# A change to a kernel

A Trainium2 kernel in raw Bass. Each change is traced through the code before it is run; then its result is given, and at the end why.

## The inputs

From the reference program:

~~~python
D_MODEL = 2048
BATCH = 1
SEQ = 256
DEPTH = 1
MIX_WIDTH = D_MODEL
RWKV_WIDTH = MIX_WIDTH // 2
RWKV_HEAD = 64
RWKV_HEADS = RWKV_WIDTH // RWKV_HEAD
DECAY_LORA = 64
AAA_LORA = 64
GATE_LORA = 160
RWKV_LN_EPS = 64e-5
ATT_WIDTH = MIX_WIDTH - RWKV_WIDTH
ATT_HEAD = 128
ATT_HEADS = ATT_WIDTH // ATT_HEAD
ATT_KV_HEADS = 2
IDX_HEADS = 16
IDX_HEAD = 64
TOPK_MAX = 256
Q_BLOCK = 128
ROPE_THETA = 500000.0
N_MEM = 256
CROSS_HEADS = 4
CROSS_HEAD = 128
D_FF = 4 * D_MODEL
NORM_EPS = 1e-5
RWKV_SPLITS = (RWKV_WIDTH, RWKV_WIDTH, RWKV_WIDTH, DECAY_LORA, AAA_LORA, GATE_LORA)
ATT_SPLITS = (ATT_WIDTH, ATT_KV_HEADS * ATT_HEAD, ATT_KV_HEADS * ATT_HEAD,
              IDX_HEADS * IDX_HEAD, IDX_HEAD, IDX_HEADS)
RWKV_COLS = sum(RWKV_SPLITS)
ATT_COLS = sum(ATT_SPLITS)
IN_COLS = RWKV_COLS + ATT_COLS
GRID_W = 64
CTX_LEN = 256
N_MIXERS = 3
N_MOD = 6
EPS = 1e-6
NEG_INF = -1e30
D_FF_2 = 5632
FFN_CONV = 3
CHUNK = 128
A_WIDTH = 2 * D_MODEL
A_GROUPS = 16
NA_HEADS = 16
def setup_inputs(seed=0):
    out = dict(first_inputs(seed))
    for name, value in second_inputs(seed + 1).items():
        if name != "x":
            out[name + "_2"] = value
    return out
def setup_inputs(seed=0):
    import zlib
    import numpy as np
    out = dict(_drawn_inputs(seed))
    spreads = {}
    factors = {'a0': 3.11,
     'k_k': 3.615,
     'lnx_w': 5.928,
     'lnx_b': 6.297,
     'norm_cross': 8.0,
     'norm_mem': 8.0,
     'norm_mlp': 7.546,
     'ffn_conv_b_2': 5.219}
    for name, (base, spread) in spreads.items():
        noise = np.random.default_rng([zlib.crc32(name.encode()), seed]).standard_normal(out[name].shape)
        drawn = base * np.exp(spread * noise) if base else spread * noise
        out[name] = jnp.asarray(drawn.astype(out[name].dtype))
    for name, factor in factors.items():
        out[name] = (out[name] * factor).astype(out[name].dtype)
    return out
~~~

## The kernel

This version passes the check below. Parts that the changes do not touch are left out, as marked.

~~~python
from contextlib import ExitStack
import numpy as np
import concourse.bass as bass
from concourse import mybir
F32 = mybir.dt.float32
F32R = mybir.dt.float32r
I32 = mybir.dt.int32
U8 = mybir.dt.uint8
ALU = mybir.AluOpType
ACT = mybir.ActivationFunctionType
AX_X = mybir.AxisListType.X
P = 128
T = 256
D = 2048
DC = D // P
# ... lines 16 to 32 left out
COL = {}
_n = 0
for _name, _w in [("spare", 24), ("norm_mix", DC), ("norm_cross", DC), ("norm_mem", DC), ("norm_mlp", DC), ("norm_final", DC),
                  ("norm_g0", DC), ("norm_g1", DC), ("final_g", DC), ("c", DC), ("ada_b", 96), ("g_v", AWC),
                  ("conv", FF2C * 8), ("mu", 27), ("w0", RWT), ("a0", RWT), ("k_k", RWT), ("k_a", RWT),
                  ("r_k", RWT), ("lnx_w", RWT), ("lnx_b", RWT), ("inv_freq", 2), ("i64", CH),
                  ("omu", 27)]:
    COL[_name] = _n
    _n += _w
NPAR = _n
NT = 48
# ... lines 44 to 49 stand in the diff
class Steps:
    def __init__(self, sems, names):
        self.sems, self.names, self.next = sems, names.split(), [0] * len(sems)
    def wait(self, eng, g, i, name):
        eng.wait_ge(self.sems[g], len(self.names) * i + self.names.index(name) + 1)
    def done(self, ins, g, name):
        assert self.names[self.next[g]] == name, (self.names[self.next[g]], name)
        self.next[g] = (self.next[g] + 1) % len(self.names)
        ins.then_inc(self.sems[g], 1)
def make_mixers(nc, at, sem, A, K, e):
    proj, par, col, one, ps, ident, act_in = (e[x] for x in "proj par col one ps ident act_in".split())
# ... lines 61 to 129 left out
    def steps(name, names):
        return Steps([sem(f"{name}{g}") for g in lanes], names)
# ... lines 132 to 150 left out
    ID = Steps([sem("index_d")], "r0u r0t r0q r1u r1t r1q ki1 ki2 ki3 wi z r2u r2t r2q " + scored(0) + "r3u r3t r3q " +
               scored(1, 2) + "q0u q0t q0q " + scored(3) + "q1u q1t q1q " + scored(4, 5) + "q2u q2t q2q " + scored(6) +
               "q3u q3t q3q " + scored(7) + "k0u k0t k0q")
    IA = Steps([sem("index_a")], "s0 s1 s2 s3 rl0 rl1 rl2 rl3 rl4 rl5 rl6 rl7 vt")
    IT = Steps([sem("index_t")], "wt h0 h1 h2 h3 h4 h5 h6 h7 vt")
    JD = Steps([sem("sel_d")], "cp " + " ".join(f"m{r}{b} r{r}{b}" for r in range(8) for b in range(2)) + " eq bi")
    JP = Steps([sem("sel_p")], "c0 c1 d0 d1")
    softmax = lambda k: f"sm{k} ma{k} mb{k} ng{k} "
    HD = Steps([sem("att_d")], "".join(softmax(k) for k in range(4)) + "rc0 rc1 rc2 rc3 " + "".join(
        (softmax(k + 4) if k < 4 else "") + (f"rc{k + 3} " if 1 <= k < 5 else "") + f"lo{k} " for k in range(8)))
    HA = Steps([sem("att_a")], "".join(f"ea{k} eb{k} " for k in range(4)) + "pc0 pc1 h0 " + "".join(
        (f"ea{k + 2} eb{k + 2} " if k < 6 else "") + (f"pc{k} " if k < 8 else "") + f"h{k - 1} " for k in range(2, 9)))
    HT = Steps([sem("att_t")], "s0 s1 s2 s3 s4 s5 s6 s7 pt0 " + "".join((f"pt{k + 1} " if k < 7 else "") + f"o{k} " for k in range(8)))
    HP = Steps([sem("att_p")], " ".join(f"na{k} nb{k}" for k in range(8)))
    RWKV_ALL = len(YD.names) * 4
    def sync(sp):
        for g in lanes:
            sp.wait_ge(YD.sems[g], RWKV_ALL)
    def loads(act):
# ... lines 170 to 187 left out
    def early_swaps(sp, stream):
        stream(0, 16)
        sp.wait_ge(rt_zero, 3)
        sp.wait_ge(e["evac_done"], 8 + 4)
        for a in (0, CH):
            sp.dma_start(kd[a:a + CH, 0, :], proj[0:CH, T_KI, 1:TW]).then_inc(kd_in, 16)
            for to, fr in ((0, 8), (8, 0)):
                sp.dma_start(kd[a + to:a + to + 8, 1, :], proj[fr:fr + 8, T_KI, 1:TW]).then_inc(kd_in, 16)
        stream(16, 28)
        sp.wait_ge(e["evac_done"], 8 + 8)
        swap_rows(sp, "r0", T_QI)
        swap_rows(sp, "r1", T_QI + 2)
    def gpsimd(pool):
# ... lines 201 to 218 left out
        evacuated = lambda n: pool.wait_ge(e["evac_done"], 8 + 4 * n)
# ... lines 220 to 222 left out
        for q in range(4):
            link(pool.tensor_scalar(ang, tp[:, 2, :], col("inv_freq", q // 2), None, ALU.mult))
# ... lines 225 to 252 left out
        for k in range(8):
            HD.wait(pool, 0, 0, f"rc{k}")
            for b, name in enumerate("ab"):
# ... lines 256 to 263 left out
    def spread_bank(i, g):
# ... lines 265 to 267 left out
    def squares_k_a(act, i):
        for g in lanes:
# ... lines 270 to 272 left out
            PA.done(act.activation(kq[i][g][:, :], tiles(n)[1], ACT.Square, scale=col("k_k", n)), g, "kq")
    def gate_a(act, i):
        for g in lanes:
            PT.wait(act, g, i, "g")
            PA.done(act.activation(gg[2 * (i % 2) + g][:, :], bank(i, g, "g")[:, T:2 * T], ACT.Copy), g, "gg")
# ... lines 278 to 282 left out
    def sigmoids_a(act, i):
        for g in lanes:
            n = 2 * i + g
            PT.wait(act, g, i, "wa")
            PA.done(act.activation(sg[i][g][:, :], bank(i, 0, "wa")[:, g * T:(g + 1) * T], ACT.Sigmoid, bias=col("w0", n)), g, "sg")
            PA.done(act.activation(aa[i][g][:, :], bank(i, 1, "wa")[:, g * T:(g + 1) * T], ACT.Sigmoid, bias=col("a0", n)), g, "aa")
    def key_gain_a(act, i):
        for g in lanes:
            n = 2 * i + g
            PA.wait(act, g, i, "aa")
            PA.done(act.activation(am[i][g][:, :], aa[i][g][:, :], ACT.Identity, scale=col("k_a", n), bias=omka[:, n:n + 1]),
                    g, "am")
    def decays_a(act, i):
        for g in lanes:
            q = 2 * (i % 2) + g
            PD.wait(act, g, i, "cs")
            PA.done(act.activation(e1[q][:, :, 1:CH + 1], chunks(cs[i][g][:, :]), ACT.Exp, scale=-C_HALF), g, "e1")
            PA.done(act.activation(e2[i][g][:, :], cs[i][g][:, :], ACT.Exp, scale=C_HALF), g, "e2")
    def turned_a(act, i):
        for g in lanes:
            PT.wait(act, g, i, "tr")
            PA.done(act.activation(aw[i][g][:, :, :, 0:CH], by_head(bank(i, g, "tr")[:, 0:T]), ACT.Copy), g, "ta")
            PA.done(act.activation(tm[i][g][:, 0, :, :], bank(i, g, "tr")[:, T:2 * T].rearrange("p (a b) -> p a b", a=2),
                                   ACT.Copy), g, "tb")
            PA.done(act.activation(tm[i][g][:, 1:3, :, :], bank(i, g, "tv").rearrange("p (a b c) -> p a b c", a=2, b=2),
                                   ACT.Copy), g, "tc")
    def scalar(act, split_first):
# ... lines 310 to 312 left out
        def unit(i):
            for g in lanes:
                CA.done(act.activation(xx[g][:, :, :, :].rearrange("p a b c -> p (a b) c"),
                                       i64.unsqueeze(1).to_broadcast([P, 8, CH]), ACT.Copy), g, "ey")
        def applied_v(i):
            for g in lanes:
                CT.wait(act, g, i, "w")
                CA.done(act.activation(aw[i][g][:, :, :, CH:P], ps[:, 4 * g + 2, 0:T].rearrange("p (h b f) -> p h b f", h=2, b=2),
                                       ACT.Copy), g, "zw")
        def product(i, lv):
            for g in lanes:
                CT.wait(act, g, i, f"p{lv}")
                CA.done(act.activation(pp[g][:, :, :], ps[:, 4 * g, 0:T].rearrange("p (a b) -> p a b", a=4), ACT.Copy),
                        g, f"c{lv}")
        def applied(i):
            for g in lanes:
                CT.wait(act, g, i, "au")
                CA.done(act.activation(pa[g][:, :, :, :], ps[:, 4 * g, :].rearrange("p (a b c) -> p a b c", a=2, b=2),
                                       ACT.Copy), g, "ac")
            for g in lanes:
                CD.wait(act, g, i, "r2")
                CA.done(act.activation(swap(y1[g][:, :]), ps[:, 4 * g + 1:4 * g + 3, P:T].rearrange("p c (b t) -> p c b t", b=2),
                                       ACT.Copy), g, "y1")
# ... lines 336 to 342 left out
        def high(i):
            for g in lanes:
                for z in lanes:
                    YD.wait(act, z, i, "yg")
                YA.done(act.activation(act_in[:, 2 * i + g, 0:T], yq[g][:, :], ACT.Copy), g, "hi")
        def exponentials(k):
            HD.wait(act, 0, 0, f"ng{k}")
            for b in range(2):
                v = sm[k][:, 0:P] if b == 0 else sm[k][:, P:384]
                HA.done(act.activation(v, v, ACT.Exp, bias=sx_[:, k, b:b + 1], accum_out=sx_[:, k, 2 + b:3 + b]),
                        0, f"e{'ab'[b]}{k}")
# ... lines 354 to 389 left out
        def turned_copy(k):
# ... lines 391 to 393 left out
            HA.done(act.activation(pt[k % 2][:, :, :], ps[:, 4 * (k % 2) + 1, 0:384].rearrange("p (a b) -> p a b", a=3),
                                   ACT.Copy), 0, f"pc{k}")
        def head(k):
            HT.wait(act, 0, 0, f"o{k}")
            HA.done(act.activation(act_in[:, 8 + k, 0:T], ps[:, 4 * (k % 2), 0:T], ACT.Copy), 0, f"h{k}")
# ... lines 399 to 402 left out
        for g in lanes:
            act.wait_ge(YD.sems[g], RWKV_ALL)
# ... lines 405 to 414 left out
    def index_scalar(act, n):
# ... lines 416 to 429 left out
        if n == 70:
            ID.wait(act, 0, 0, "k0q")
            act.wait_ge(e["sh_done"], MIXED.index(T_K + 1) + 1)
# ... lines 433 to 445 left out
        if n == 63:
            IT.wait(act, 0, 0, "vt")
            IA.done(act.activation(proj[:, T_VA:T_VA + 2, 1:TW], ps[:, 1, :].rearrange("p (a b) -> p a b", a=2), ACT.Copy),
# ... lines 449 to 452 left out
    def index_vector(dve, n):
# ... lines 454 to 499 left out
        if n == 72:
            dve.wait_ge(mk_in, 32)
            dve.tensor_scalar(omka, col("k_a", 0, RWT), -1.0, 1.0, ALU.mult, ALU.add).then_inc(pre_d, 1)
# ... lines 503 to 513 left out
        if n == 88:
            dve.wait_ge(e["sh_done"], MIXED.index(T_R + 1) + 1)
            bonus_d(dve, 0)
        if n == 94:
            dve.wait_ge(e["sh_done"], MIXED.index(T_V + 1) + 1)
# ... lines 519 to 541 left out
    def index_tensor(pe, g, s):
# ... lines 543 to 550 left out
        evacuated = lambda n: pe.wait_ge(e["evac_done"], 8 + 4 * n)
# ... lines 552 to 633 left out
    def key_d(dve, i):
        for g in lanes:
            n = 2 * i + g
            PT.wait(dve, g, i, "rb")
            pd(dve, i, g, "kk", dve.scalar_tensor_tensor(kk[i][g][:, :], tiles(n)[1], col("k_k", n), bank(i, g, "rb")[:, 0:T],
# ... lines 639 to 643 left out
    def bonus_d(dve, i):
        for g in lanes:
# ... lines 646 to 648 left out
            pd(dve, i, g, "bp", dve.scalar_tensor_tensor(bp[i][g][:, :], tiles(n)[0], col("r_k", n), tb[i][g][:, 1, :],
# ... lines 650 to 671 left out
    def vector(dve, split_first):
# ... lines 673 to 745 left out
        def normed(i):
            for g in lanes:
# ... lines 748 to 750 left out
                yd_(i, g, "yn", dve.scalar_tensor_tensor(y, y, col("lnx_w", n), spread_bank(i, g), ALU.mult, ALU.mult), True)
                yd_(i, g, "yo", dve.scalar_tensor_tensor(y, y, col("lnx_b", n), bo[q][:, :], ALU.add, ALU.add), True)
# ... lines 753 to 770 left out
        def reciprocal(k):
            HA.wait(dve, 0, 0, f"eb{k}")
            hd_(f"rc{k}", dve.reciprocal(sx_[:, k, 2:4], sx_[:, k, 2:4]))
# ... lines 774 to 894 left out
    def tensor(pe):
# ... lines 896 to 898 left out
        def chunk_products(i):
            for g in lanes:
# ... lines 901 to 904 left out
                if i == 0 and g:
                    pe.wait_ge(e["evac_done"], e["p_done"])
# ... lines 907 to 1026 left out
        def inverse(i):
            for g in lanes:
                YD.wait(pe, g, i, "vi")
                YT.done(spread(pe, spread_bank(i, g), rv[g][:, 4:8]), g, "vb")
# ... lines 1031 to 1042 left out
        def turned_p(k):
            HP.wait(pe, 0, 0, f"nb{k}")
# ... lines 1045 to 1113 left out
    return dict(sync=sync, early_swaps=early_swaps, gpsimd=gpsimd, scalar=scalar, vector=vector, tensor=tensor, loads=loads,
                late_loads=late_loads, lora_act=lora_act, index_scalar=index_scalar,
                index_vector=index_vector, index_tensor=index_tensor, lo=HD.sems[0], lo_all=len(HD.names))
def schedule(loop, iters, lens, split, evac, primed=0, ahead=None, aside=None, tail_first=False, early=None, first=None):
    S, R = sum(lens), RING + 1
# ... lines 1119 to 1171 left out
class Lin:
    def __init__(self, n0, g0, lens, iters):
        self.n0, self.g0, self.lens, self.iters, self.S = n0, g0, lens, iters, sum(lens)
# ... lines 1175 to 1178 left out
    def group(self, i, g):
        return self.g0 + i * len(self.lens) + g
    def tile(self, i, g, t):
        return 4 * self.group(i, g) + t
    def bank(self, g, t):
        return 4 * ((self.g0 + g) % 2) + t
def build(nc, A, out):
# ... lines 1186 to 1188 left out
    def sems(names):
        return [sem(x) for x in names.split()]
# ... lines 1191 to 1200 left out
    O_RAW, O_HI, O_LO, O_XN, O_ACT, O_P = 16 * K, 32 * K, 48 * K, 64 * K, 96 * K, 128 * K
    O_KV = O_P + (NT * TW * 4 + 31) // 32 * 32
    O_ADA = O_KV + 8 * K
    O_PAR = O_ADA + 8 * K
    O_TMP = O_PAR + (NPAR * 4 + 31) // 32 * 32
    h = at("h", [P, DC, T], 0)
# ... lines 1207 to 1209 left out
    xn = at("xn", [P, DC, 2 * T], O_XN, F32R)
    act_in = at("act_in", [P, DC, 2 * T], O_ACT, F32R)
# ... lines 1212 to 1218 left out
    rstd = at("rstd", [P, T], O_TMP + 9 * K)
    ident = at("ident", [P, P], O_TMP + 10 * K)
    ones = at("ones", [P, P], O_TMP + 10 * K + 512)
    mod = at("mod", [P, 96 + 2 * DC], O_TMP + 11 * K)
    zero = at("zero", [P, 1], O_TMP + 11 * K + 576)
    gq = at("gq", [P, 2, DC], O_TMP + 11 * K + 608)
    memx = at("memx", [P, DC, T], O_KV)
# ... lines 1226 to 1230 left out
    sx = at("sx", [P, 4, 2, T], O_P + 8 * K)
    pxt = at("pxt", [P, 2, 4, P], O_P + 44 * K)
    stx = at("stx", [P, 4, 4], O_PAR + 4 * (COL["spare"]))
# ... lines 1234 to 1245 left out
    nfg = at("nfg", [P, DC], O_TMP + 11 * K + 928)
# ... lines 1247 to 1250 left out
    fin = at("fin", [P, DC, T], O_P + 16 * K)
    ps = ctx.enter_context(nc.psum_tensor("ps", [P, 8, 512], F32))
    def col(name, j=0, n=1):
        c = COL[name] + j
        return par[:, bass.ds(c, n)] if not isinstance(c, int) else par[:, c:c + n]
    def one(x):
        return x.rearrange("p a c -> p (a c)")
    L, n, g = {}, 0, 0
    for name, it, lens in [("w_in", 6, [8, 8]), ("mix_out", 1, [8] * 4), ("kv", 1, [8, 8]), ("q", 1, [8]),
                           ("o", 1, [2] * 4), ("mlp", 4, [8] * 8), ("a_v", 4, [8, 8]), ("a_uo", 2, [8] * 8),
                           ("ffn", 2, [8] * 12), ("ffn_tail", 1, [8] * 6 + [6] * 4)]:
        L[name] = Lin(n, g, lens, it)
# ... lines 1263 to 1266 left out
    AHEAD = {"mix_out": "kv", "kv": "q", "q": "o", "o": "mlp", "mlp": "a_v", "a_v": "a_uo", "a_uo": "ffn",
             "ffn": "ffn_tail"}
    FED = ("w_in", "mlp", "a_v", "ffn")
# ... lines 1270 to 1273 left out
    w_landed = [sem(f"w_landed{r}") for r in range(RING)]
    x_in = [sem(f"x_in{q}") for q in range(4)]
    ada_landed = [sem(f"ada_landed{r}") for r in range(4)]
    hi_done, lo_done, slot_used, tile_done, hl_done, evac_done = sems(
        "hi_done lo_done slot_used tile_done hl_done evac_done")
    ada_sum, mod_done, c_in, c_done, gq_done, r_kept = sems("ada_sum mod_done c_in c_done gq_done r_kept")
    par_in, const_in, mem_in, mix_in, out_in = sems("par_in const_in mem_in mix_in out_in")
    sq_done, ss_done, stat_done, rt_done, rs_done, rstd_done = sems(
# ... lines 1282 to 1289 stand in the diff
    NORM = {nm: k for k, nm in enumerate(["mix", "mem", "cross", "mlp", "final", "g0", "g1", "out"])}
    SQ, k = {}, 0
    for nm, c in [("mix", 16), ("mem", 16), ("cross", 16), ("mlp", 16), ("final", 28), ("g1", 16),
                  ("out", 16)]:
        SQ[nm] = (k, k + c)
        k += c
    XP = {nm: 16 * k for k, nm in enumerate(["mix", "mem", "cross", "mlp", "g0", "g1"])}
    HS = {"mix_out": (0, "cross"), "mlp": (16, "final"), "a_uo": (80, "g1"),
          "ffn": (112, "out"), "ffn_tail": (144, "out")}
    SQ_AT = {"mix_out": SQ["cross"][0], "o": SQ["mlp"][0], "mlp": SQ["final"][0], "a_uo": SQ["g1"][0],
             "ffn": SQ["out"][0], "ffn_tail": SQ["out"][0]}
    stat_bank = {nm: L[ph].bank(0, 0) for nm, ph in [("mix", "w_in"),
                                                     ("mlp", "mlp"), ("final", "a_v"), ("g0", "a_v"),
                                                     ("g1", "ffn")]}
    stat_bank["mem"], stat_bank["cross"] = L["mix_out"].bank(0, 1), L["kv"].bank(1, 0)
    stat_bank["out"] = L["ffn_tail"].bank(10, 0)
    SPREADS = ["mix", "mlp", "g0", "g1", "out"]
    spread_bank = {nm: 4 - 4 * (stat_bank[nm] // 4) + 1 for nm in SPREADS}
    stat_bank["mlp"] = L["mlp"].bank(1, 0)
    spread_bank["mlp"] = stat_bank["mlp"] + 2
# ... lines 1310 to 1312 left out
    AI = {"mlp": 0, "a_uo": 64, "ffn": 96, "ffn_tail": 128}
# ... lines 1314 to 1320 left out
    mixer = make_mixers(nc, at, sem, A, K, dict(O_HI=O_HI, O_ACT=O_ACT, O_KV=O_KV, proj=proj, par=par,
                                                col=col, one=one, ps=ps, ident=ident, act_in=act_in,
                                                evac_done=evac_done, apart=apart, preload=preload, memx=memx, mem_in=mem_in, par_in=par_in,
                                                O_HL=O_TMP, O_RAW=O_RAW, O_ADA=O_ADA, xn_ready=xn_ready, sh_done=sh_done,
                                                p_done=8 + 4 * 12))
    norm_after = {"mlp": L["mlp"].g0, "final": L["a_v"].g0,
                  "g0": L["a_v"].g0, "g1": L["ffn"].g0, "out": L["ffn_tail"].g0 + 10}
    FT = {"ffn": 0, "ffn_tail": 64}
    FC = {"ffn": 0, "ffn_tail": 32}
    def tile_wait(eng, lin, i, g, t):
        if t < 3:
# ... lines 1332 to 1343 stand in the diff
                XD.wait(act, 0, 0, f"ng{k}")
                for b in range(2):
                    XA.done(act.activation(sx[:, k, b, :], sx[:, k, b, :], ACT.Exp,
                                           bias=stx[:, k, b:b + 1], accum_out=stx[:, k, 2 + b:3 + b]), 0, f"e{k}{b}")
            if 1 <= k <= 4:
                q = k - 1
                XT.wait(act, 0, 0, f"pt{q}")
                if q >= 2:
# ... lines 1352 to 1357 stand in the diff
                q = k - 2
                XT.wait(act, 0, 0, f"o{q}")
                XA.done(act.activation(act_in[:, q, 0:T], ps[:, 6 + q % 2, 0:T], ACT.Copy), 0, f"h{q}")
# ... lines 1361 to 1367 stand in the diff
                XD.done(dve.tensor_scalar(sx[:, k, :, :], ps[:, k, :].rearrange("p (a b) -> p a b", a=2),
                                          ATT_SCALE, None, ALU.mult), 0, f"sm{k}")
                XD.wait(dve, 0, 0, f"sm{k}")
                XD.done(dve.tensor_reduce(stx[:, k, 0:2], sx[:, k, :, :], AX_X, ALU.max), 0, f"mx{k}")
                XD.wait(dve, 0, 0, f"mx{k}")
                XD.done(dve.tensor_scalar(stx[:, k, 0:2], stx[:, k, 0:2], -1.0, None, ALU.mult), 0, f"ng{k}")
            if 1 <= k <= 4:
                q = k - 1
# ... lines 1376 to 1386 stand in the diff
                XD.done(dve.tensor_tensor(act_in[:, q, T:2 * T], ps[:, 6 + q % 2, 0:T],
# ... lines 1388 to 1400 stand in the diff
                for m in range(2):
                    ins = pe.transpose(ps[:, 4 + k % 2, (2 * m + b) * P:(2 * m + b + 1) * P], sx[:, k, b, m * P:(m + 1) * P],
                                       ident[:, :])
            XT.done(ins, 0, f"pt{k}")
        turned(0)
        for k in range(4):
            if k < 3:
                turned(k + 1)
            XA.wait(pe, 0, 0, f"pc{k}")
            if k >= 2:
                XD.wait(pe, 0, 0, f"lo{k - 2}")
# ... lines 1412 to 1415 left out
    v_summed, v_root, v_scaled, w_scaled, mixed, shaped = sems("v_summed v_root v_scaled w_scaled mixed shaped")
# ... lines 1417 to 1420 left out
    def rstd_scalar(act):
        preload(act, ACT.Sqrt)
        act.wait_ge(v_summed, 2)
        act.activation(avs[:, 2, :], avs[:, 1, :], ACT.Sqrt, scale=-2.0).then_inc(v_root, 1)
        act.wait_ge(v_summed, 6)
        act.wait_ge(mix_in, 32)
        for k in range(4):
            w = slice(4 * k, 4 * k + 4)
            act.activation(wsr[0][:, w, :], wst[:, w, :], ACT.Copy, scale=avs[:, 3, 0:1]).then_inc(w_scaled, 1)
# ... lines 1430 to 1448 left out
    def shape(dve, k):
        for gr in range(4 * k, 4 * k + 4):
            dve.wait_ge(mixed, gr + 1)
            for q in range(2):
                dve.scalar_tensor_tensor(
                    vmix[:, 2 * gr + q, :].rearrange("p (n t) -> p n t", n=2),
                    ps[:, mix_bank(k) + gr % 4, q * T:(q + 1) * T].rearrange("p (n t) -> p n t", n=2),
                    col("g_v", 2 * gr + q), bsb[:, gr:gr + 1, :].to_broadcast([P, 2, P]), ALU.mult, ALU.add)\
                   .then_inc(shaped, 1)
    def mixing(pe, g, s):
# ... lines 1459 to 1462 left out
        k = MIX_AT.index((g, s))
        pe.wait_ge(w_scaled, k + 1)
        pe.wait_ge(v_scaled, k + 1)
        pe.wait_ge(evac_done, 8 + 4 * (uo.g0 + g))
# ... lines 1467 to 1474 left out
    def _(sp):
        for q in range(4):
            sp.dma_start(h[:, 4 * q:4 * q + 4, :], A["xT"][:, 4 * q:4 * q + 4, :]).then_inc(x_in[q], 16)
        def load(n, r):
            sp.wait_ge(lo_done, n + 1)
            sp.dma_start(raw[:, r, :], A["stream"][bass.ds(n, 1), :, :].rearrange("a p c -> (a p) c"))\
              .then_inc(w_landed[r], 16)
        def load_ada(m, r):
            sp.wait_ge(ada_sum, m + 1)
            sp.dma_start(ada_land[r], A["ada"][bass.ds(m, 1), :, :].rearrange("a p c -> (a p) c"))\
              .then_inc(ada_landed[r], 16)
        def stream(n0, n1):
            with sp.Fori(0, (n1 - n0) // 4) as q:
# ... lines 1488 to 1490 left out
        mixer["early_swaps"](sp, stream)
        stream(28, first)
        mixer["sync"](sp)
        for r in range(RING):
            load(first + r, r)
        sp.wait_ge(mixer["lo"], mixer["lo_all"])
        def stream_with_ada(n0, m0, count):
            with sp.Fori(0, (count - 4) // 4) as q:
# ... lines 1499 to 1504 left out
                load(n0 + 2 * count - 4 + r, r)
        mlp, a_v, uo = L["mlp"], L["a_v"], L["a_uo"]
        stream(first + 4, mlp.n0 + 4)
        stream_with_ada(mlp.n0, 0, ADA_MLP)
        stream(a_v.n0, a_v.n0 + 4)
        stream_with_ada(a_v.n0, ADA_MLP, ADA_V)
        stream(uo.n0, uo.n0 + 68)
# ... lines 1512 to 1520 stand in the diff
        pool.memset(proj[:, :, 0:1], 0.0).then_inc(cols_zero, 1)
        pool.memset(zero[:, :], 0.0).then_inc(cols_zero, 1)
        pool.memset(ones[:, :], 1.0).then_inc(cols_zero, 1)
        def sum_squares(nm):
            n0 = SQ[nm][0]
            if NORM[nm] > 0 and nm != "mem":
                pool.wait_ge(stat_done, 1 if nm == "cross" else NORM[nm])
# ... lines 1528 to 1536 left out
                if two:
                    acc, new, first = (sg, tg[:, q // 2 % 4, :], q == 1) if q % 2 else (ss, tt[:, q // 2 % 4, :], q == 0)
                if first:
                    pool.tensor_copy(acc[:, :], new).then_inc(ss_done, 1)
                else:
                    pool.tensor_tensor(acc[:, :], acc[:, :], new, ALU.add).then_inc(ss_done, 1)
        mixer["gpsimd"](pool)
        pool.memset(gq[:, 0, :], 1.0).then_inc(gq_done, 1)
# ... lines 1545 to 1557 stand in the diff
                r = p % RING
                act.wait_ge(w_landed[r], 16 * (lin.n0 // 4 + i * (lin.S // 4) + p // 4 + 1))
                act.wait_ge(slot_used, lin.slot(i, p) + 1)
                act.activation(whi[:, r, :], raw[:, r, :], ACT.Copy).then_inc(hi_done, 1)
            return f
        def half(lin, i, g, t):
            tile_wait(act, lin, i, g, t)
            act.wait_ge(evac_done, lin.tile(i, g, t) + 5)
            act.activation(hl[:, t, :], ps[:, lin.bank(g, t), T:2 * T], ACT.Copy).then_inc(hl_done, 1)
        def squares(src, dst, n0, chunks=range(DC)):
# ... lines 1568 to 1571 left out
        def norm(nm):
# ... lines 1573 to 1575 left out
            act.activation(y, x, ACT.Sqrt, scale=-2.0).then_inc(rs_done, n)
        def prepare(nm, shift=None, chunks=range(DC), ahead=None):
# ... lines 1578 to 1584 left out
        def residual(nm, i, down):
            def f(g):
                def q(t):
# ... lines 1588 to 1590 left out
                    act.wait_ge(h_sum, HS[nm][0] + 16 * i + j + 1)
                    act.activation(tt[:, t, :], h[:, j, :], ACT.Square).then_inc(sq_done, 1)
                    if nm == "mlp" and j < 12:
                        if j >= 4:
                            act.wait_ge(ss_done, SQ_AT[nm] + 2 * (j - 4) + 2)
                        act.activation(tg[:, t, :], h[:, j, :], ACT.Square, scale=col("norm_final", j)).then_inc(sq_done, 1)
# ... lines 1597 to 1602 left out
        def high(nm, i, m):
            act.wait_ge(r_done, AI[nm] + 16 * i + m + 1)
            act.activation(act_in[:, m, 0:T], tt[:, m % 4, :], ACT.Copy).then_inc(ah_done, 1)
        def run(nm, evac, aside=None, early=None):
            lin = L[nm]
            schedule(unrolled if nm in ("w_in", "a_v", "a_uo") else loop, lin.iters, lin.lens, split(lin), lambda i, g, t: evac(lin, i, g, t),
                     primed(nm), split(L[AHEAD[nm]]) if nm in AHEAD and nm not in LATE else None, aside, nm in TAIL_FIRST, early,
                     split(L[THEN[nm]]) if nm in THEN else None)
        act.wait_ge(cols_zero, 2)
# ... lines 1612 to 1615 left out
        split(L["w_in"])(0, 0)
        norm("mix")
        split(L["w_in"])(0, 1)
        prepare("mix", ahead=split(L["w_in"]))
        act.wait_ge(par_in, 16)
        def w_in(lin, i, g, t):
            def before(t):
                j = 8 * i + 4 * g + t
                if j in MIXED:
                    c = MIXED.index(j)
                    if c >= 4:
                        act.wait_ge(sh_done, c - 3)
                    act.wait_ge(evac_done, lin.tile(i, g, t) + 9)
                    act.activation(tt[:, c % 4, :], proj[:, j, 0:T], ACT.Identity, bias=zero[:, :], scale=col("mu", mu_of(j)))\
                       .then_inc(mb_done, 1)
# ... lines 1631 to 1636 stand in the diff
                mixer["late_loads"](act)
            mixer["index_scalar"](act, n)
        run("w_in", w_in, index)
        mixer["scalar"](act, split(L["mix_out"]))
        act.wait_ge(mixer["lo"], mixer["lo_all"])
        act.dma_start(one(cbc[:, :, :]), A["crow"].to_broadcast([P, D])).then_inc(c_in, 16)
        def mem_norm(i, p):
            if p < 9:
# ... lines 1645 to 1647 left out
            if MEM_AT + 1 < p <= MEM_AT + 1 + DC:
# ... lines 1649 to 1652 left out
        def cross_norm(i, p):
            if p == CROSS_AT:
                norm("cross")
            if CROSS_AT + 1 < p <= CROSS_AT + 1 + DC // 2:
                prepare("cross", None, range(2 * (p - CROSS_AT - 2), 2 * (p - CROSS_AT - 1)))
        def values(lin, b):
# ... lines 1659 to 1664 left out
            act.activation(vx[:, :, b, :], ps[:, lin.bank(1, 2 * b), :].rearrange("p (a c) -> p a c", a=4), ACT.Copy)\
               .then_inc(evac_done, 2)
# ... lines 1667 to 1675 left out
        def gained(i, p):
# ... lines 1677 to 1680 left out
            j0 = 4 * (5, 6, 8, 10).index(p)
            for j in range(j0, j0 + 4):
                act.wait_ge(evac_done, L["o"].tile(0, j // 4, j % 4) + 9)
                act.activation(xn[:, j, 0:T], h[:, j, :], ACT.Identity, bias=zero[:, :], scale=col("norm_mlp", j)).then_inc(xh_done, 1)
# ... lines 1685 to 1702 left out
        prepare("g0", 0, ahead=split(L["a_v"]))
        def a_v(lin, i, g, b):
# ... lines 1705 to 1712 left out
            act.activation(v, ps[:, lin.bank(g, 2 * b), :].rearrange("p (a c) -> p a c", a=2), ACT.Gelu_apprx_tanh)\
               .then_inc(evac_done, 2)
            act.wait_ge(evac_done, lin.tile(i, g, 2 * b + 1) + 9)
# ... lines 1716 to 1719 left out
        def a_uo(lin, i, g, t):
            def gelu(t):
                act.wait_ge(evac_done, lin.tile(i, g, t) + 9)
# ... lines 1723 to 1730 left out
        def ffn(nm, up):
            def f(lin, i, g, t):
# ... lines 1733 to 1735 left out
                def middle(t):
                    act.wait_ge(evac_done, lin.tile(i, g, t) + 9)
# ... lines 1738 to 1741 left out
                    act.activation(yc[:, t, :], zc[:, t, 1:T + 1], ACT.Identity, bias=w(3), scale=w(1))\
                       .then_inc(y_done, 1)
                def gate(t):
                    if t < 2:
                        act.wait_ge(y_sum, 2 * (k4 + t) + 2)
                        act.activation(yc[:, t, :], yc[:, t, :], ACT.Silu).then_inc(s_done, 1)
                def hi(t):
                    if t >= 2:
                        high(nm, i, 2 * g + t - 2)
                staged(t, lambda t: half(lin, i, g, t), middle, gate, hi)
            return f
# ... lines 1753 to 1758 stand in the diff
        dve.sem_inc(evac_done, 8)
        dve.sem_inc(ada_sum, 4)
        links = [0]
        loop = looped(dve)
        def split(lin):
            def f(i, p):
                r = p % RING
                n = lin.slot(i, p)
                dve.wait_ge(hi_done, n + 1)
                dve.tensor_tensor(wlo[:, r, :], raw[:, r, :], whi[:, r, :].bitcast(F32), ALU.subtract)\
                   .then_inc(lo_done, 1)
            return f
        def sum_ada(n):
# ... lines 1772 to 1775 left out
            dve.tensor_tensor_reduce(ada_land[r], ada_land[r], cbc[:, half, :], 1.0,
                                     mod[:, q:q + 1] if half else col("ada_b", q), ALU.mult, ALU.add, mod[:, q:q + 1])\
# ... lines 1778 to 1785 left out
        def add(lin, i, g, t, dst):
            dve.wait_ge(hl_done, lin.tile(i, g, t) + 1)
            dve.tensor_tensor(dst, ps[:, lin.bank(g, t), 0:T], hl[:, t, :], ALU.add).then_inc(evac_done, 1)
        def norm(nm, eps, eps_then=None):
# ... lines 1790 to 1792 left out
            if nm in norm_after:
                dve.wait_ge(evac_done, 8 + 4 * norm_after[nm])
            wide = nm in ("mem", "cross")
            half_x, root, y, sq = ((nx[:, 0, :], nx[:, 1, :], rstd[:, :], nx[:, 1, :]) if wide else
# ... lines 1797 to 1815 left out
            RS["g0" if n == 2 else nm] = links[0]
        def scale_of(nm):
            return ps[:, spread_bank[nm], 0:T]
        def prepare(nm, src, gain, shift=None, chunks=range(DC), ahead=None):
# ... lines 1820 to 1825 left out
            for j in chunks:
                r = rstd[:, :] if nm in ("mem", "cross") else scale_of(nm)
                if j == 0 and nm in SPREADS:
                    dve.wait_ge(spread_done, SPREADS.index(nm) + 1)
                if nm == "g0" and j == 4:
                    dve.tensor_copy(rstd[:, :], ps[:, spread_bank[nm], T:2 * T]).then_inc(h_normed, 1)
                    dve.wait_ge(h_normed, 1)
# ... lines 1833 to 1840 left out
            if j == DC - 1:
                low(j)
        def residual(nm, i, down, gate=None):
            def f(g):
                def q(t):
# ... lines 1846 to 1853 left out
                    dve.wait_ge(evac_done, L[nm].tile(i, g, t) + 9)
# ... lines 1855 to 1859 left out
                    ins.then_inc(h_sum, 1)
# ... lines 1861 to 1863 left out
            dve.wait_ge(ah_done, AI[nm] + 16 * i + m + 1)
            dve.tensor_tensor(act_in[:, m, T:2 * T], tt[:, m % 4, :], act_in[:, m, 0:T].bitcast(F32), ALU.subtract)\
               .then_inc(ai_ready, 1)
        def run(nm, evac, aside=None, early=None):
            lin = L[nm]
            schedule(unrolled if nm in ("w_in", "mlp", "a_v", "a_uo") else loop, lin.iters, lin.lens, split(lin), lambda i, g, t: evac(lin, i, g, t),
                     primed(nm), split(L[AHEAD[nm]]) if nm in AHEAD and nm not in LATE else None, aside, nm in TAIL_FIRST, early,
                     split(L[THEN[nm]]) if nm in THEN else None)
# ... lines 1872 to 1879 stand in the diff
        dve.wait_ge(omu_done, 1)
        def w_in(lin, i, g, t):
            def mix(t):
                j = 8 * i + 4 * g + t
                if j in MIXED:
                    dve.wait_ge(mb_done, MIXED.index(j) + 1)
                    x = proj[:, j, 1:TW]
                    dve.scalar_tensor_tensor(x, x, col("omu", mu_of(j)), tt[:, MIXED.index(j) % 4, :], ALU.mult, ALU.add)\
                       .then_inc(sh_done, 1)
            staged(t, lambda t: add(lin, i, g, t, proj[:, 8 * i + 4 * g + t, 1:TW]), mix)
        run("w_in", w_in, lambda i, p: mixer["index_vector"](dve, 16 * i + p))
        dve.wait_ge(sh_done, len(MIXED))
        mixer["vector"](dve, split(L["mix_out"]))
        dve.wait_ge(mem_in, 16)
        def mem_norm(i, p):
            if p == MEM_AT:
                norm("mem", EPS_1)
            if MEM_AT < p <= MEM_AT + DC:
                prepare("mem", memx, lambda j: col("norm_mem", j), None, [p - MEM_AT - 1])
        run("mix_out", lambda lin, i, g, t: residual("mix_out", i, 0)(g)(t), mem_norm)
        def cross_norm(i, p):
            if p == CROSS_AT:
                norm("cross", EPS_1)
            if CROSS_AT < p <= CROSS_AT + DC // 2:
                prepare("cross", h, lambda j: col("norm_cross", j), None,
# ... lines 1905 to 1907 left out
        dve.wait_ge(evac_done, 8 + 4 * L["o"].g0)
        cross_vector(dve, split(L["o"]))
        def o(lin, i, g, t):
            j = 4 * g + t
            tile_wait(dve, lin, i, g, t)
            dve.tensor_tensor(h[:, j, :], h[:, j, :], ps[:, lin.bank(g, t), 0:T], ALU.add).then_inc(evac_done, 1)
        def gained(i, p):
# ... lines 1915 to 1918 left out
            j0 = 4 * (6, 7, 9, 11).index(p)
            for j in range(j0, j0 + 4):
                dve.wait_ge(xh_done, XP["mlp"] + j + 1)
                dve.scalar_tensor_tensor(xn[:, j, T:2 * T], h[:, j, :], col("norm_mlp", j), xn[:, j, 0:T].bitcast(F32),
# ... lines 1923 to 1927 left out
        def mlp(lin, i, g, t):
            def up(t):
# ... lines 1930 to 1932 left out
                dve.wait_ge(evac_done, lin.tile(i, g, t) + 9)
                dve.scalar_tensor_tensor(tt[:, t, :], tt[:, t, :], 0.0, rstd[:, :], ALU.max, ALU.mult)\
# ... lines 1935 to 1940 left out
        def beside_mlp(i, p):
            if (i, p) == (0, 8):
                norm("mlp", EPS_1)
            if (i, p) == (0, 9):
                dve.wait_ge(spread_done, SPREADS.index("mlp") + 1)
                dve.tensor_copy(rstd[:, :], scale_of("mlp")).then_inc(r_kept, 1)
# ... lines 1947 to 1949 left out
        def modulation(n, gain, nm):
            dve.wait_ge(ada_sum, 4 + n)
            dst = 96 if nm == "g0" else 96 + DC
            k = 1 if nm == "g0" else 3
            dve.scalar_tensor_tensor(mod[:, dst:dst + DC], mod[:, gain:gain + DC], 1.0, col("norm_" + nm, 0, DC),
                                     ALU.add, ALU.mult).then_inc(mod_done, 1)
            dve.wait_ge(mod_done, k)
        modulation(ADA_MLP, 16, "g0")
        dve.tensor_tensor(nfg[:, :], mod[:, 96:96 + DC], col("norm_final", 0, DC), ALU.mult).then_inc(mod_done, 1)
        norm("final", EPS_1, EPS_2)
        dve.wait_ge(mod_done, 2)
        prepare("g0", h, lambda j: nfg[:, j:j + 1], 0, ahead=split(L["a_v"]))
        def final_norm(i, p):
            if p % 2:
                sum_ada(ADA_MLP + 8 * i + (p - 5) // 2)
            elif i < 2:
                j = 8 * i + (p - 6) // 2
                dve.scalar_tensor_tensor(h[:, j, :], h[:, j, :], col("norm_final", j), rstd[:, :], ALU.mult, ALU.mult)\
                   .then_inc(h_normed, 1)
        run("a_v", lambda lin, i, g, t: None, final_norm)
        dve.wait_ge(h_normed, 1 + DC)
# ... lines 1971 to 1992 left out
        prepare("g1", h, lambda j: mod[:, 96 + DC + j:97 + DC + j], 48, ahead=split(L["ffn"]))
# ... lines 1994 to 2018 left out
                        dve.wait_ge(y_sum, 2 * (k4 + t) + 2)
                        dve.tensor_tensor(tt[:, m % 4, :], yc[:, t - 2, :], yc[:, t, :], ALU.mult).then_inc(r_done, 1)
                def lo(t):
                    if t >= 2:
                        low(nm, i, 2 * g + t - 2)
                staged(t, z, taps, product, lo)
            return f
# ... lines 2026 to 2035 stand in the diff
        pe.sem_inc(slot_used, RING)
        def group(lin, i, g, x, ready, aside=None):
            p0, n = lin.ends[g] - lin.lens[g], lin.lens[g]
            def wide(s, c, t, stop=False):
                return pe.matmul(ps[:, lin.bank(g, t), :], whi[:, (p0 + s) % RING, c * 512 + t * P:c * 512 + (t + 1) * P],
                                 x[:, 2 * s + c, :], start=s + c == 0, stop=stop)
            def narrow(s, c, t):
# ... lines 2043 to 2050 left out
            for s in range(n - 1):
# ... lines 2052 to 2054 left out
                for c in range(2):
                    if ready:
                        pe.wait_ge(ready[0], ready[1] + 2 * s + c + 1)
                    for t in range(4):
                        if s + c == 0:
                            pe.wait_ge(evac_done, lin.tile(i, g, t) + 1)
                        wide(s, c, t)
                if lin is not L["w_in"]:
# ... lines 2063 to 2083 left out
        def group_one_sum(lin, g, x):
            p0, n = lin.ends[g] - lin.lens[g], lin.lens[g]
            for s in range(n):
                r = (p0 + s) % RING
                pe.wait_ge(lo_done, lin.slot(0, p0 + s) + 1 + RING)
                for t in range(4):
                    if s == 0:
                        pe.wait_ge(evac_done, lin.tile(0, g, t) + 1)
# ... lines 2092 to 2100 left out
        def group_by_token(lin, i, g, ready):
            p0 = lin.ends[g] - lin.lens[g]
            for s in range(lin.lens[g]):
                r = (p0 + s) % RING
                pe.wait_ge(lo_done, lin.slot(i, p0 + s) + 1 + RING)
                for c in range(2):
# ... lines 2107 to 2111 left out
                    for b in range(2):
                        if first:
                            pe.wait_ge(evac_done, lin.tile(i, g, 2 * b + 1) + 1)
# ... lines 2115 to 2130 left out
        def stat(nm, after=None):
            b = stat_bank[nm]
            pe.wait_ge(ss_done, SQ[nm][1] - (0 if nm in ("mem", "cross") else 4))
            if after is not None:
                pe.wait_ge(evac_done, 4 * after + 2)
# ... lines 2136 to 2159 left out
        def spread(nm):
            b = spread_bank[nm]
            pe.wait_ge(rstd_done, RS[nm])
            for k in (5, 4) if nm == "g0" else (4,):
                for c in range(2):
                    o = T * (nm == "g0" and k == 4) + c * P
                    ins = pe.transpose(ps[:, b, o:o + P], nt[:, k, c:c + 1].to_broadcast([P, P]), ident[:, :])
            ins.then_inc(spread_done, 1)
        pe.wait_ge(cols_zero, 3)
        for _ in range(20):
            pe.matmul(ps[:, stat_bank["mix"] + 2, 0:P], ones[:, :], ones[:, :], start=True, stop=True)
        for j in range(DC):
            pe.wait_ge(sq_done, j + 1)
            for c in range(2):
                ins = pe.matmul(ps[:, stat_bank["mix"] + c, 0:1], tt[:, j % 4, c * P:(c + 1) * P], ones[:, 0:1],
                                start=j == 0, stop=j == DC - 1)
            ins.then_inc(stat_done if j == DC - 1 else ss_done, 1)
        pe.wait_ge(const_in, 16)
        spread("mix")
        lin = L["w_in"]
        for i in range(lin.iters):
            for g in range(2):
                group(lin, i, g, xn, (xn_ready, XP["mix"]) if i + g == 0 else None,
                      lambda g, s: mixer["index_tensor"](pe, 2 * i + g, s))
        mixer["tensor"](pe)
        def mem_norm(g, s):
            if (g, s) == (0, 0):
                pe.wait_ge(mixer["lo"], mixer["lo_all"] - 1)
            if (g, s) == (0, 7):
                pe.wait_ge(mixer["lo"], mixer["lo_all"])
            if (g, s) == (1, 2):
                pe.wait_ge(evac_done, 9 + L["mix_out"].tile(0, 0, 1))
                stat("mem")
            if (g, s) == (2, 0):
                pe.wait_ge(rt_done, NORM["mem"] + 1)
        run("mix_out", act_in, None, mem_norm)
        def cross_norm(g, s):
            if (g, s) == (0, 5):
                stat("cross", L["kv"].group(0, 1))
        group(L["kv"], 0, 0, xn, (xn_ready, XP["mem"]), cross_norm)
# ... lines 2200 to 2206 stand in the diff
            group_one_sum(L["o"], g, act_in)
        def mlp_norm(i):
            def f(g, s):
                if (i, g, s) == (0, 0, 4):
                    pe.wait_ge(evac_done, 8 + 4 * L["mlp"].g0)
                    stat("mlp")
                if (i, g, s) == (0, 0, 7):
                    spread("mlp")
# ... lines 2215 to 2222 left out
        stat("final", L["a_v"].g0)
        spread("g0")
        lin = L["a_v"]
        for i in range(lin.iters):
            for g in range(2):
                group_by_token(lin, i, g, XP["g0"] if i + g == 0 else None)
# ... lines 2229 to 2232 left out
        stat("g1", L["ffn"].g0)
# ... lines 2234 to 2236 left out
        run("ffn_tail", lambda g: xn if g < 6 else act_in,
            lambda i, g: {6: (ai_ready, AI["ffn_tail"])}.get(g))
        stat("out", L["ffn_tail"].g0 + 10)
# ... lines 2240 to 2255 left out
def _arrays(x):
    f = {k: np.asarray(v) for k, v in x.items()}
    w_in = f["w_in"][0]
# ... lines 2259 to 2264 left out
    s = _slots(w_in, groups)
# ... lines 2266 to 2295 left out
    put("final_g", _chunks(f["final_g_2"]))
# ... lines 2297 to 2338 left out
    feat = lambda v: np.ascontiguousarray(v.T.reshape(DC, P, T).transpose(1, 0, 2))
# ... lines 2340 to 2345 left out
def kernel(**inputs):
# ... lines 2347 to 2350 left out
    A = {k: nc.dram_tensor(f"in_{k}", v.shape, mybir.dt.from_np(v.dtype), kind="ExternalInput").ap()
         for k, v in arrays.items()}
    out = nc.dram_tensor("out", (P, DC, T), F32, kind="ExternalOutput").ap()
# ... lines 2354 to 2357 left out
~~~

## The check

Each version is built for the chip and then run in the instruction-level simulator with its race detector on. The run must end, and the outputs must be finite and agree with the reference within bounds. A version can fail by a data race, a semaphore race, a deadlock, NaN or inf, wrong values, a read of memory that it has not written, or a refusal by the build. The simulator fills memory that was never written with NaN and refuses most reads of bytes that still belong to an earlier tile.

## Change 1, to the kernel above

~~~diff
--- before.py
+++ after.py
@@ -44,6 +44,7 @@
 T_LORA, T_KI, T_QI, T_Q, T_KA, T_VA, T_K, T_R, T_V = 0, 3, 4, 12, 20, 22, 24, 32, 40
 MU_OF = {T_R: 0, T_K: 8, T_V: 16, T_LORA: 24}
 MIXED = [0, 1, 2] + list(range(T_K, NT))
+FIN = 11
 C_HALF = float(np.exp(-0.5))
 TW = T + 1
 C_ID, C_ONES, C_BLK1, C_BLK64, C_ROPE, C_ROPEI, C_DUP, C_DUPR = range(8)
@@ -1282,8 +1283,8 @@
         "sq_done ss_done stat_done rt_done rs_done rstd_done")
     rs2_done, spread_done, xp_done, xh_done, xn_ready = sems("rs2_done spread_done xp_done xh_done xn_ready")
     h_sum, r_done, ah_done, ai_ready, g_done, v_done = sems("h_sum r_done ah_done ai_ready g_done v_done")
-    cols_zero, h_normed, fin_done = sems("cols_zero h_normed fin_done")
-    x_t, x_a, x_d = sems("x_t x_a x_d")
+    cols_zero, h_normed, fin_done, fin_gained, fin_scaled, fin_rstd = sems("cols_zero h_normed fin_done fin_gained fin_scaled fin_rstd")
+    x_t, x_a, x_d, x_p = sems("x_t x_a x_d x_p")
     mb_done, sh_done, omu_done = sems("mb_done sh_done omu_done")
     m_t, m_a, m_d = sems("m_t m_a m_d")
     y_done, y_sum, s_done, pads = sems("y_done y_sum s_done pads")
@@ -1332,12 +1333,12 @@
             eng.wait_ge(tile_done, 3 * lin.group(i, g) + t + 1)
         else:
             eng.wait_ge(slot_used, lin.slot(i, lin.ends[g]) + RING)
+    XP2 = Steps([x_p], "nb0 nb1 nb2 nb3")
     XT = Steps([x_t], "s0 s1 s2 s3 pt0 pt1 o0 pt2 o1 pt3 o2 o3")
     XA = Steps([x_a], "e00 e01 e10 e11 pc0 e20 e21 pc1 h0 e30 e31 pc2 h1 pc3 h2 h3")
-    XD = Steps([x_d], "sm0 mx0 ng0 sm1 mx1 ng1 rc0 na0 nb0 sm2 mx2 ng2 rc1 na1 nb1 sm3 mx3 ng3 rc2 na2 nb2 lo0 "
-                      "rc3 na3 nb3 lo1 lo2 lo3")
+    XD = Steps([x_d], "sm0 mx0 ng0 sm1 mx1 ng1 rc0 na0 sm2 mx2 ng2 rc1 na1 sm3 mx3 ng3 rc2 na2 lo0 "
+                      "rc3 na3 lo1 lo2 lo3")
     def cross_scalar(act, split):
-        split(0, 0)
         preload(act, ACT.Exp)
         for k in range(6):
             if k < 4:
@@ -1352,6 +1353,8 @@
                     XT.wait(act, 0, 0, f"o{q - 2}")
                 XA.done(act.activation(pxt[:, q % 2, :, :], ps[:, 4 + q % 2, :].rearrange("p (a b) -> p a b", a=4),
                                        ACT.Copy), 0, f"pc{q}")
+            if k == 1:
+                split(0, 0)
             if k == 4:
                 split(0, 1)
             if k >= 2:
@@ -1361,7 +1364,6 @@
         split(0, 2)
         split(0, 3)
     def cross_vector(dve, split):
-        split(0, 0)
         for k in range(7):
             if k < 4:
                 XT.wait(dve, 0, 0, f"s{k}")
@@ -1376,11 +1378,9 @@
                 XA.wait(dve, 0, 0, f"e{q}1")
                 XD.done(dve.reciprocal(stx[:, q, 2:4], stx[:, q, 2:4]), 0, f"rc{q}")
                 XD.wait(dve, 0, 0, f"rc{q}")
-                for b in range(2):
-                    XD.done(dve.tensor_scalar(sx[:, q, b, :], sx[:, q, b, :], stx[:, q, 2 + b:3 + b], None, ALU.mult),
-                            0, f"n{'ab'[b]}{q}")
-            if k == 4:
-                split(0, 1)
+                XD.done(dve.tensor_scalar(sx[:, q, 0, :], sx[:, q, 0, :], stx[:, q, 2:3], None, ALU.mult), 0, f"na{q}")
+            if k >= 4 and k < 6:
+                split(0, k - 4)
             if k >= 3:
                 q = k - 3
                 XA.wait(dve, 0, 0, f"h{q}")
@@ -1388,13 +1388,19 @@
                                           act_in[:, q, 0:T].bitcast(F32), ALU.subtract), 0, f"lo{q}")
         split(0, 2)
         split(0, 3)
+    def cross_gpsimd(pool):
+        for k in range(4):
+            XD.wait(pool, 0, 0, f"rc{k}")
+            XP2.done(pool.tensor_scalar(sx[:, k, 1, :], sx[:, k, 1, :], stx[:, k, 3:4], None, ALU.mult), 0, f"nb{k}")
     def cross_tensor(pe):
         for k in range(4):
+            pe.wait_ge(evac_done, 9 + L["q"].tile(0, 0, k))
             for b in range(2):
                 ins = pe.matmul(ps[:, k, b * T:(b + 1) * T], qx[:, k, b * P:(b + 1) * P], kv[:, k, :], start=True, stop=True)
             XT.done(ins, 0, f"s{k}")
         def turned(k):
-            XD.wait(pe, 0, 0, f"nb{k}")
+            XD.wait(pe, 0, 0, f"na{k}")
+            XP2.wait(pe, 0, 0, f"nb{k}")
             if k >= 2:
                 XA.wait(pe, 0, 0, f"pc{k - 2}")
             for b in range(2):
@@ -1512,9 +1518,11 @@
         sp.wait_ge(mixed, 16)
         stream_with_ada(uo.n0 + 64, ADA_MLP + ADA_V, ADA_V)
         stream(L["ffn"].n0, NSLOT)
-        for q in range(4):
-            sp.wait_ge(fin_done, 4 * q + 4)
-            sp.dma_start(out[:, 4 * q:4 * q + 4, :], fin[:, 4 * q:4 * q + 4, :]).then_inc(out_in, 16)
+        for a, b in ((0, 4), (4, 8), (8, FIN)):
+            sp.wait_ge(fin_done, b)
+            sp.dma_start(out[:, a:b, :], fin[:, a:b, :]).then_inc(out_in, 16)
+        sp.wait_ge(fin_scaled, DC - FIN)
+        sp.dma_start(out[:, FIN:DC, :], fin[:, FIN:DC, :]).then_inc(out_in, 16)
         sp.wait_ge(out_in, 64)
     @block.gpsimd
     def _(pool):
@@ -1545,13 +1553,17 @@
         pool.tensor_tensor(gq[:, 1, :], col("norm_final", 0, DC), col("norm_final", 0, DC), ALU.mult).then_inc(gq_done, 1)
         sum_squares("mem")
         sum_squares("cross")
+        cross_gpsimd(pool)
         for nm in ("mlp", "final", "g1", "out"):
             sum_squares(nm)
+        pool.wait_ge(fin_rstd, 1)
+        for j in range(FIN, DC):
+            pool.wait_ge(fin_gained, j - FIN + 1)
+            pool.tensor_tensor(fin[:, j, :], fin[:, j, :], rstd[:, :], ALU.mult).then_inc(fin_scaled, 1)
     @block.scalar
     def _(act):
         act.dma_start(par[:, :], A["par"]).then_inc(par_in, 16)
         act.dma_start(ident[:, :], A["const"][:, C_ID, :]).then_inc(const_in, 16)
-        mixer["loads"](act)
         loop = looped(act)
         def split(lin):
             def f(i, p):
@@ -1631,6 +1643,8 @@
             staged(t, lambda t: half(lin, i, g, t), before)
         def index(i, p):
             n = 16 * i + p
+            if n == 12:
+                mixer["loads"](act)
             if n == 20:
                 mixer["lora_act"](act)
             if n == 60:
@@ -1753,6 +1767,9 @@
         run("ffn", ffn("ffn", 8))
         run("ffn_tail", ffn("ffn_tail", 6))
         norm("out")
+        for j in range(FIN, DC):
+            act.wait_ge(h_sum, HS["ffn_tail"][0] + j + 1)
+            act.activation(fin[:, j, :], h[:, j, :], ACT.Copy, scale=col("final_g", j)).then_inc(fin_gained, 1)
     @block.vector
     def _(dve):
         dve.sem_inc(lo_done, RING)
@@ -1872,8 +1889,8 @@
         for q in range(4):
             dve.wait_ge(x_in[q], 16)
         dve.wait_ge(par_in, 16)
+        split(L["w_in"])(0, 0)
         norm("mix", EPS_1)
-        split(L["w_in"])(0, 0)
         prepare("mix", h, lambda j: col("norm_mix", j), ahead=split(L["w_in"]))
         dve.wait_ge(cols_zero, 2)
         dve.tensor_scalar(col("omu", 0, 27), col("mu", 0, 27), -1.0, 1.0, ALU.mult, ALU.add).then_inc(omu_done, 1)
@@ -2026,10 +2043,11 @@
         run("ffn", ffn("ffn", 8))
         run("ffn_tail", ffn("ffn_tail", 6))
         norm("out", EPS_2)
-        for j in range(DC):
-            if j == 0:
-                dve.wait_ge(spread_done, SPREADS.index("out") + 1)
-            dve.scalar_tensor_tensor(fin[:, j, :], h[:, j, :], col("final_g", j), scale_of("out"), ALU.mult, ALU.mult)\
+        dve.wait_ge(spread_done, SPREADS.index("out") + 1)
+        dve.tensor_copy(rstd[:, :], scale_of("out")).then_inc(fin_rstd, 1)
+        dve.wait_ge(fin_rstd, 1)
+        for j in range(FIN):
+            dve.scalar_tensor_tensor(fin[:, j, :], h[:, j, :], col("final_g", j), rstd[:, :], ALU.mult, ALU.mult)\
                .then_inc(fin_done, 1)
     @block.tensor
     def _(pe):
@@ -2200,7 +2218,6 @@
         pe.wait_ge(rt_done, NORM["cross"] + 1)
         group_by_token(L["kv"], 0, 1, XP["mem"])
         run("q", act_in, (xn_ready, XP["cross"]))
-        pe.wait_ge(evac_done, 8 + 4 * L["o"].g0)
         cross_tensor(pe)
         XD.wait(pe, 0, 0, "lo3")
         for g in range(4):
~~~

### Trace

1. Hunks in order.
- `FIN = 11`; new semaphores `fin_gained`, `fin_scaled`, `fin_rstd`, `x_p`.
- `XP2` counts nb0..nb3; `XD` loses its nb names.
- `cross_scalar`: `split(0, 0)` moves to k==1. `cross_vector`: splits 0 and 1 move to k=4 and k=5, and only na is scaled there.
- `cross_gpsimd` scales `sx[:, k, 1, :]`.
- `cross_tensor` waits on `evac_done` per head, replacing the single wait in the tensor block; `turned` waits for na and nb.
- Output: three stores on `fin_done`, one on `fin_scaled`.
- Pool gains cross work and a final loop over j=11..15; ACT gains the gain multiply into `fin`; DVE copies the scale into `rstd` and does j=0..10.
- `mixer["loads"]` moves to n==12 of w_in; the first DVE `split(L["w_in"])(0, 0)` moves before `norm("mix")`.

2. Do the `XD` names match the issue order? DVE trips: k=0 sm0 mx0 ng0; k=1 sm1 mx1 ng1 rc0 na0; k=2 sm2 mx2 ng2 rc1 na1; k=3 sm3 mx3 ng3 rc2 na2 lo0; k=4 rc3 na3 lo1; k=5 lo2; k=6 lo3. The new string lists exactly these, 24 names. `done` would assert otherwise, and it does not. `XP2` is issued nb0..nb3 in order by Pool alone.

3. Is the Pool scaling ordered? It reads `sx[:, k, 1, :]`, written by the ACT exp e{k}1, and `stx[:, k, 3:4]`, written by the reciprocal. Pool waits for rc{k}. DVE issued that reciprocal after `XA.wait(dve, 0, 0, f"e{q}1")`, so the exp is covered through DVE. DVE's na touches only `sx[:, q, 0, :]`. The PE transposes read both halves after na{k} and nb{k}. All operands are SBUF with a [P,1] scalar, so Pool's lack of a PSUM port is not an obstacle.

4. Could Pool reach cross_gpsimd too late, or block later work? It follows `sum_squares("cross")`, whose result the cross norm and hence q depend on. o3 needs nb3, so the order mem, cross, cross softmax, mlp is that of the data. No cycle shows.

5. Is the removed PE wait fully replaced? Group bases: w_in 12 groups, mix_out g0=12, kv 16, q 18, o 19. The old wait was 8+76=84. The new one is 9+72+k = 81..84. q's banks are 4*(18%2)+t = 0..3, and head k writes `ps[:, k, ...]`, so bank k is exactly tile k's bank.

6. Could 81 be reached with other increments while tile 0 is unevacuated? Before q the count is 80, including the two increments of 2 by ACT for kv group 17. If evacuation goes through `half` and `add`, ACT's half for q follows its kv `values` copies, and `half` also waits for 77+t. DVE's add waits for `hl_done`, so tile increments land in order after 80. The q run's own evacuation lines are left out. `half` and `add` give the bank's two readers, both finished when add increments.

7. Banks 4 to 7: turned(0) writes bank 4, formerly the kv values. It waits for na0, issued by DVE after `dve.wait_ge(evac_done, 8 + 4 * L["o"].g0)`, which remains. That is the full 84, so the dropped wait's remaining cover reaches PE through DVE. While PE writes bank 1, DVE may add from bank 2: different banks, no collision.

8. Do the moved o splits deadlock? ACT: split 0 after pc0, split 1 at k=4 after pc3, then 2 and 3 after the loop. DVE: split 0 at k=4 needs `hi_done` from ACT k=1. ACT's pc3 at k=4 needs pt3, which needs na3 (issued before DVE's k=4 split) and nb3. DVE split 1 at k=5 needs ACT k=4. ACT's h2 follows and feeds lo2. At the end DVE's lo3 needs h3 at ACT k=5. Slots stay in ascending order on both engines, so `lo_done` counts keep their meaning, and SP's loads of the o slots depend only on earlier `lo_done` values. Closed.

9. DVE's early split before `norm("mix")`: it waits `hi_done` 1. ACT issues its `split(L["w_in"])(0, 0)` before its own `norm("mix")`, so no ACT step waiting for DVE's `norm("mix")` lies in front on the printed lines. `slot_used` is primed by `pe.sem_inc(slot_used, RING)`, and the load's `lo_done` by DVE's own earlier `sem_inc`. No cycle.

10. `mixer["loads"]` at n==12: the body, its destinations and most consumers are left out. Could a consumer block the way to n==12? SP's `early_swaps` streams 16 slots, then waits for `rt_zero` 3 from Pool. Whether Pool waits for a load before that increment, and whether ACT splits slot 16 before index(0,12), is unseen. The printed consumer `dve.wait_ge(mk_in, 32)` is at n==72, and `lora_act` is at 20; both are later. w_in is unrolled, so n is a plain integer, and p=12 is already a valid trip (n==60 is i=3, p=12).

11. Output tail. ACT writes `fin[:, 11..15, :]`, at O_P+27K to O_P+32K, after `norm("out")`. That norm needs DVE's scaling of the statistics, hence all of h, so ffn's elementwise users of that area should have drained; the buffer addresses there are left out. h waits are 144+12=156 up to 160, which is 144+16, the phase's sixteen chunks. A Copy with a [P,1] scale is also used for `wsr`.

12. `rstd`: DVE copies PSUM to SBUF, increments `fin_rstd`, and both DVE and Pool wait for 1, so the same-engine read-after-write the Trainium skill warns about (the pipeline drain does not make it safe) is guarded. Earlier printed uses of `rstd` are DVE's own. Pool multiplies fin in place after `fin_gained` 1..5; each increment is from ACT in order.

13. Stores: `fin_done` 4, 8, 11 are DVE's eleven increments; `fin_scaled` 5 is DC-FIN. Four DMAs of 16 give `out_in` 64. Ranges 0-4, 4-8, 8-11, 11-16 cover all chunks. The arithmetic h·g·r differs only in rounding order.

14. Weighing: no printed line yields a fault. The riskiest new access is the PE write of bank k after only 81+k evacuations, closed by `pe.wait_ge(evac_done, 9 + L["q"].tile(0, 0, k))` matching bank k. The residual risk is the unseen body of the moved loads. The forecast is a pass.

Verdict before the run: it passes the check (chance of passing: 77 in 100).

### Result

The version passed the check.

## Why change 1 passed

A near version failed with a data race:

~~~text
PsumBankConflict: PSUM bank conflict (core 0): Activation READ(ps) and the earlier DVE READ(ps) both use PSUM bank 1, partitions 0-31, and nothing orders them: the earlier instruction is DVE instruction #3106 and engine Activation is only synchronized with DVE instructions through #3098.
[cut]
~~~

From that version to this one:

~~~diff
--- before.py
+++ after.py
@@ -1771,6 +1771,4 @@
             act.wait_ge(h_sum, HS["ffn_tail"][0] + j + 1)
             act.activation(fin[:, j, :], h[:, j, :], ACT.Copy, scale=col("final_g", j)).then_inc(fin_gained, 1)
-        act.wait_ge(spread_done, SPREADS.index("out") + 1)
-        act.activation(rstd[:, :], ps[:, spread_bank["out"], 0:T], ACT.Copy).then_inc(fin_rstd, 1)
     @block.vector
     def _(dve):
@@ -2046,8 +2044,9 @@
         run("ffn_tail", ffn("ffn_tail", 6))
         norm("out", EPS_2)
+        dve.wait_ge(spread_done, SPREADS.index("out") + 1)
+        dve.tensor_copy(rstd[:, :], scale_of("out")).then_inc(fin_rstd, 1)
+        dve.wait_ge(fin_rstd, 1)
         for j in range(FIN):
-            if j == 0:
-                dve.wait_ge(spread_done, SPREADS.index("out") + 1)
-            dve.scalar_tensor_tensor(fin[:, j, :], h[:, j, :], col("final_g", j), scale_of("out"), ALU.mult, ALU.mult)\
+            dve.scalar_tensor_tensor(fin[:, j, :], h[:, j, :], col("final_g", j), rstd[:, :], ALU.mult, ALU.mult)\
                .then_inc(fin_done, 1)
     @block.tensor
~~~

The tail is where it could most easily have broken. `spread("out")` leaves the scale in PSUM bank 1: `ffn_tail` starts at group 103, so `bank(10, 0)` is 4*(113%2) = 4 and `spread_bank["out"]` is 4-4+1 = 1.

Two engines need that scale. Here only `dve.tensor_copy(rstd[:, :], scale_of("out")).then_inc(fin_rstd, 1)` reads it from PSUM. DVE's eleven products and Pool's five then read `rstd` in SBUF, each after `wait_ge(fin_rstd, 1)`. ACT's new tail work reads only `h` and `par`.

In the near version ACT copied bank 1 into `rstd` while DVE's loop read `scale_of("out")` directly. Both waited only for `spread_done`, which orders PE before each reader and not the readers against each other. The message names this: Activation READ and DVE READ, bank 1, with ACT synchronized only through #3098 and the DVE read at #3106. That #3106 is one of the loop's products is likely.

The deciding rule stands in the message and in the Trainium skill's PSUM page: two engines may not access one bank and quadrant unordered, reads against reads included. On a chip the near version would risk `PSUM_COLLISION` and wrong reads (not run).

The trace in hindsight. The forecast was right. Step 12 met the deciding line, "DVE copies PSUM to SBUF", but checked only the SBUF side, the order of the accesses to `rstd` and `fin`; it never asked who else reads bank 1, and step 14 named another access as riskiest.

Step 13 is false in "differs only in rounding order": the old line computed (h·g)·r, and ACT's h·g followed by Pool's ·r keeps that grouping.

The other counts hold: 24 `XD` names, waits 81 to 84 against the old 84, q in banks 0 to 3, `h_sum` 156 to 160, four stores giving 64.

Steps 6, 10 and 11 rested partly on left-out lines. The pass settles for the simulator the moved `mixer["loads"]` and the reuse of the `fin` area.

To carry over. When final work on a PSUM result is split between engines, list every engine that reads that bank: a shared wait on the producer does not order two readers, so let one engine copy it to SBUF and signal the rest.
